# A change to a kernel

A Trainium2 kernel in raw Bass. Each change is traced through the code before it is run; then its result is given, and at the end why.

## The inputs

From the reference program:

~~~python
D_MODEL = 1024
BATCH = 1
SEQ = 1024
DEPTH = 2
DEC_BATCH = 8
DEC_SEQ = 16
PAST_LEN = 256
CHUNK = 64
N_MIXERS = 2
N_S5_LAYERS = (DEPTH + 1) // 2
N_MLSTM_LAYERS = DEPTH // 2
S5_GROUP_CH = 16
S5_GROUPS = D_MODEL // S5_GROUP_CH
S5_STATE = 64
MLSTM_PROJ = 2
MLSTM_INNER = MLSTM_PROJ * D_MODEL
MLSTM_HEADS = 4
MLSTM_HEAD_DIM = MLSTM_INNER // MLSTM_HEADS
MLSTM_CONV = 4
QKV_BLOCK = 4
N_QKV_BLOCKS = MLSTM_INNER // QKV_BLOCK
D_FF = 2816
FFN_CONV = 3
NORM_EPS = 1e-6
LN_EPS = 1e-5
F_BIAS_LO = 3.0
F_BIAS_HI = 6.0
kernel_name = "s5_mlstm_interleaved_streaming_step"
~~~

The reference program's inputs, by name, type and shape:

~~~text
x_prompt: float32 [1, 1024, 1024]
x_sample: float32 [8, 16, 1024]
state_s5_re: float32 [1, 8, 64, 64]
state_s5_im: float32 [1, 8, 64, 64]
state_mlstm_C: float32 [1, 8, 4, 512, 512]
state_mlstm_n: float32 [1, 8, 4, 512]
state_mlstm_m: float32 [1, 8, 4]
state_mlstm_conv: float32 [1, 8, 3, 2048]
state_ffn_conv: float32 [2, 8, 2, 5632]
norm_g: float32 [2, 4, 1024]
s5_A_re: float32 [1, 64, 64]
s5_A_im: float32 [1, 64, 64]
s5_log_dt: float32 [1, 64]
s5_B_re: float32 [1, 64, 64, 16]
s5_B_im: float32 [1, 64, 64, 16]
s5_C_re: float32 [1, 64, 16, 64]
s5_C_im: float32 [1, 64, 16, 64]
s5_D: float32 [1, 1024]
s5_w_glu: float32 [1, 1024, 2048]
mlstm_w_up: float32 [1, 1024, 4096]
mlstm_conv_w: float32 [1, 4, 2048]
mlstm_conv_b: float32 [1, 2048]
mlstm_wq: float32 [1, 512, 4, 4]
mlstm_wk: float32 [1, 512, 4, 4]
mlstm_wv: float32 [1, 512, 4, 4]
mlstm_w_gate: float32 [1, 6144, 8]
mlstm_b_gate: float32 [1, 8]
mlstm_norm_g: float32 [1, 2048]
mlstm_skip: float32 [1, 2048]
mlstm_w_down: float32 [1, 2048, 1024]
ffn_w_up: float32 [2, 1024, 5632]
ffn_conv_w: float32 [2, 3, 5632]
ffn_conv_b: float32 [2, 5632]
ffn_w_down: float32 [2, 2816, 1024]
~~~

## The kernel

This version passes the check below. Parts that the changes do not touch are left out, as marked.

~~~python
from collections import namedtuple
from contextlib import ExitStack
import numpy as np
import concourse.bass as bass
from concourse import mybir
F32 = mybir.dt.float32
F32R = mybir.dt.float32r
I32 = mybir.dt.int32
ALU = mybir.AluOpType
ACT = mybir.ActivationFunctionType
AX = mybir.AxisListType
P = 128
D = 1024
KD = D // P
SEQ, STREAMS, STEPS = 1024, 8, 16
T = SEQ + STREAMS * STEPS
NB = 3
# ... lines 18 to 22 left out
SC = STREAMS * STEPS // L
SH = STEPS // L
PAIRS = GROUPS // 2
BATCH = 8
# ... lines 27 to 30 left out
INNER, HEADS, DH = 2048, 4, 512
IT = INNER // P
HT = DH // P
# ... lines 34 to 40 left out
class Env:
    def __init__(self, nc, outer):
        self.nc, self.outer, self.scope = nc, outer, outer
        self.count, self.held = 0, []
# ... lines 45 to 47 left out
    def at(self, name, shape, where, dt=F32):
        self.count += 1
        return self.nc.alloc_sbuf_tensor_at(f"{name}_{self.count}", list(shape), dt, offset=where)
    def sem(self, name):
        self.count += 1
        handle = self.nc.alloc_semaphore(name=f"{name}_{self.count}")
        self.held.append(handle)
        return handle
# ... lines 56 to 62 left out
class Link:
    def __init__(self, eng, sem):
        self.eng, self.sem, self.n = eng, sem, 0
# ... lines 66 to 71 left out
    env.ident = env.sb("ident", [P, P])
    env.ones = env.sb("ones", [P, P])
    env.cst = env.sb("cst", [P, 4])
# ... lines 75 to 87 left out
    env.eps, env.ln_eps, env.half_pi = env.cst[:, 0:1], env.cst[:, 1:2], env.cst[:, 2:3]
class Chain:
    def __init__(self, eng, sem):
        self.eng, self.sem, self.n = eng, sem, 0
    def mark(self, ins):
        self.n += 1
# ... lines 94 to 100 stand in the diff
SLOTS = SH + 1 + SJ + 1
CW = PC + SC
def s5(env, i, x_dram, h_head, h_rest, outs):
    nc, bank = env.nc, env.bank
    H4, NBAT = 4, PAIRS // 4
    HALVES = 2 * NBAT
    us_d, z_d = env.dram("us_d", [P, D]), env.dram("z_d", [NBAT, P, 8, CW])
    def at(name, shape, where, dt=F32):
        env.count += 1
        return nc.alloc_sbuf_tensor_at(f"{name}_{env.count}", list(shape), dt, offset=where)
    spot, places = S5_BASE, {}
# ... lines 112 to 124 left out
    toep = [at(f"toep{k}", [P, 8, P], pl[w]) for k, w in enumerate(("toep0", "toep1", "ct"))]
# ... lines 126 to 131 left out
    prod = [at(f"prod{k}", [P, 2048], pl[w]) for k, w in enumerate(("t0", "t1", "bar0", "wt0"))]
# ... lines 133 to 136 left out
    wt = [at(f"wt{k}", [P, 2, BATCH, P], w) for k, w in enumerate((pl["wt0"], pl["z0"], pl["z0"] + 8192, pl["bar0"]))]
# ... lines 138 to 151 left out
    last, fin_s = at("last", [P, 2, STREAMS, PAIRS], pl["brow"]), at("fin_s", [P, 2, 2, P], pl["brow"] + 2048)
    fin_p = at("fin_p", [PAIRS, 2, P], pl["w"])
    sem = env.sem
# ... lines 155 to 187 left out
    with nc.Block() as block:
# ... lines 189 to 228 left out
        def _(pool):
            for k, b in enumerate((i["s5_B_re"], i["s5_B_im"])):
# ... lines 231 to 246 left out
            for k in range(4):
                row = slice(32 * k, 32 * k + SC)
                pool.tensor_copy(us[row, :, :, :], us_raw[row, :, :].rearrange("p j (g c) -> p g j c", c=CH)).then_inc(us_laid, 1)
# ... lines 250 to 265 left out
            def rest(b):
                pool.wait_ge(headed, 3 * b + 3)
                for dst, head, tokens in zip(spread_of(h_rest, b), spread_of(h_head, b), tokens_of(b)):
                    m = pool.tensor_tensor(dst, tokens, head.bitcast(F32), ALU.subtract)
# ... lines 270 to 406 left out
        def _(act):
            for k, c in enumerate((i["s5_C_re"], i["s5_C_im"])):
                act.dma_start(crow[:, k, :, :], c[0].rearrange("g c n -> (g c) n").rearrange("(q r) n -> r q n", r=P)).then_inc(c_in, 16)
            for k, h in enumerate((i["state_s5_re"], i["state_s5_im"])):
# ... lines 411 to 449 left out
            for p in range(PAIRS):
                act.wait_ge(summed, p + 1)
                sums = bank[4 + p % 4][:, 0:2 * CW].rearrange("n (r c) -> n r c", r=2)
                act.activation(st[:, :, 0:SH, p, :], sums[:, :, 0:SC].rearrange("n r (h s) -> n r h s", s=STREAMS), ACT.Copy)
                act.activation(st[:, :, SH + 2:, p, :], sums[:, :, SC:].rearrange("n r (j g) -> n r j g", g=SG), ACT.Copy).then_inc(left, 1)
# ... lines 455 to 476 left out
            def heads(b):
                act.wait_ge(z_moved[b % 2], 80 * (b // 2 + 1) + (48 if b == NBAT - 1 else 0))
                act.wait_ge(z_moved_pool[b % 2], 48 * (b // 2 + 1 - (b == NBAT - 1)))
                for dst, tokens in zip(spread_of(h_head, b), tokens_of(b)):
                    act.activation(dst, tokens, ACT.Copy).then_inc(headed, 1)
# ... lines 482 to 497 left out
        def _(dve):
# ... lines 499 to 579 left out
            for n in range(PAIRS // BATCH):
                ps, dst = slice(BATCH * n, BATCH * n + BATCH), bar[n % 2]
# ... lines 582 to 585 left out
                dve.tensor_copy(dst[:, :, :, L - 1, :], bb[:, :, ps, :]).then_inc(barred, 1)
                t = [x[:, 0:BATCH * (L - 1) * CH].rearrange("p (q j c) -> p q j c", j=L - 1, c=CH) for x in (btmp, otmp)]
                by = [bcast(pwr[:, r, :, ps].rearrange("p j q -> p q j"), 3, CH) for r in range(2)]
                for o in range(2):
                    mark(tt(dst[:, o, :, 0:L - 1, :], bcast(bb[:, o, ps, :], 2, L - 1), by[0], ALU.mult))
                    mark(tt(t[o], bcast(bb[:, 1 - o, ps, :], 2, L - 1), by[1], ALU.mult))
                sync()
                for o in range(2):
                    out = dst[:, o, :, 0:L - 1, :]
# ... lines 595 to 637 left out
            def sweep(ps, n):
                row = lambda k: st[:, :, k, ps, :].rearrange("p r q g -> p r (q g)")
# ... lines 640 to 643 left out
                for j in range(1, SJ):
                    advance(row(SH + 1 + j), row(SH + 2 + j), by, kind)
# ... lines 646 to 671 left out
            def sweep_samples():
                row = lambda c: st[:, :, SH - c, :, :].rearrange("p r q s -> p r (q s)")
                kind = prod[1][:, 0:1024].rearrange("p (k r m) -> p k r m", k=2, r=2)
                by = tab[:, :, :, :, :].rearrange("p k r q g -> p k r (q g)")
                for c in range(SH):
                    advance(row(c), row(c + 1), by, kind)
# ... lines 678 to 682 left out
            for k, size in enumerate(PARTS):
# ... lines 684 to 693 left out
            for b in range(NBAT - 2, NBAT):
                dve.wait_ge(headed, 3 * b + 3)
                for dst, head, tokens in zip(spread_of(h_rest, b), spread_of(h_head, b), tokens_of(b)):
                    dve.tensor_tensor(dst, tokens, head.bitcast(F32), ALU.subtract)
PAIRS_PART = [k for k, size in enumerate(PARTS) for _ in range(size // 4)]
def held(eng, counter):
    eng.sem_inc(counter, 1)
class Weights:
    def __init__(self, env):
        self.raw = [env.sb(f"w_raw{k}", [P, D]) for k in range(2)]
        self.head = [env.sb(f"w_head{k}", [P, D], F32R) for k in range(2)]
        self.rest = [env.sb(f"w_rest{k}", [P, D], F32R) for k in range(2)]
        self.landed = [env.sem(f"w_landed{k}") for k in range(2)]
        self.rounded, self.split, self.used = env.sem("w_rounded"), env.sem("w_split"), env.sem("w_used")
        self.freed = env.sem("w_freed")
    def load(self, sp, n, slot, src, first=False):
# ... lines 710 to 713 left out
    def _arrived(self, eng, n, slot, first):
        eng.wait_ge(self.landed[slot], 8 * n + 16 - 8 * slot)
        if not first:
            eng.wait_ge(self.used, n - 1)
    def round(self, act, n, slot, first=False):
        self._arrived(act, n, slot, first)
        act.activation(self.head[slot][:, :], self.raw[slot][:, :], ACT.Copy).then_inc(self.rounded, 1)
    def subtract(self, dve, n, slot, first=False):
# ... lines 722 to 727 left out
def up_tile(pe, env, n, slot, x_head, x_rest, banks):
# ... lines 729 to 731 left out
        for lhs, rhs, first, last in ((w.head, x_head, k == 0, False), (w.head, x_rest, False, False),
                                      (w.rest, x_head, False, k == KD - 1)):
# ... lines 734 to 736 left out
    m.then_inc(w.used, 1)
# ... lines 738 to 740 left out
        env.scope = scope
# ... lines 742 to 759 left out
    head = taps - 1
    return u[:, 0:head + SEQ], u[:, head + SEQ:width].rearrange("p (s t) -> p s t", s=STREAMS)
class Renewal:
    COUNT = STREAMS * HEADS
# ... lines 764 to 777 stand in the diff
    def unit(self, b, n):
        return b * 3 + (n // 2 - 1)
    def half(self, b, n):
# ... lines 781 to 789 stand in the diff
        return whole.rearrange("(p e t) k -> p e t k", e=2, t=2)[:, n % 2, :, :]
    def inside(self, b, n):
        return not isinstance(b, int) or 0 <= 6 * b + n - 2 < self.HALVES
# ... lines 793 to 799 stand in the diff
        sp.dma_start(self.room[n % 2][:, :, :], self.rows_of(self.old, b, n)).then_inc(self.old_in[n % 2], 16)
    def store(self, sp, b, n):
        sp.wait_ge(self.renewed, self.half(b, n) + 1)
        sp.dma_start(self.rows_of(self.new, b, n), self.room[n % 2][:, :, :]).then_inc(self.stored[n % 2], 16)
    def sync(self, sp, b, p, n):
# ... lines 805 to 808 left out
        if self.inside(b, n - 3):
            self.load(sp, b, n - 3)
    def ended(self, sp):
        for k in range(2):
            sp.wait_ge(self.stored[k], 16 * self.COUNT)
# ... lines 814 to 823 stand in the diff
        by = self.decay[:, u:u + 1] if isinstance(u, int) else self.decay[:, bass.ds(u, 1)]
        dve.wait_ge(self.old_in[n % 2], (u + 1) * 16)
        dve.wait_ge(self.grown, self.half(b, n) + 1)
        dve.scalar_tensor_tensor(out=room[:, :, :], in0=room[:, :, :], scalar=by, in1=self.sums[:, :].rearrange("p (t k) -> p t k", t=2),
                                 op0=ALU.mult, op1=ALU.add).then_inc(self.renewed, 1)
# ... lines 829 to 835 left out
FRONT_ROOM = S5_BASE + 69344
class Norm:
    def __init__(self, env, f, x_dram, post, pre, h_head, h_rest, x, sq, wide, small, gathers=0):
        self.env, self.f, self.x_dram, self.post, self.pre = env, f, x_dram, post, pre
        self.h_head, self.h_rest, self.x, self.sq, self.wide = h_head, h_rest, x, sq, wide
        self.root, self.inv = small[0:2], small[2:4]
        sem = env.sem
        self.x_in, self.stored, self.split, self.renewed = ([sem(f"{n}{c}") for c in range(NB)] for n in ("x_in", "stored", "split", "renewed"))
        self.squared, self.summed, self.rooted, self.inverted = (sem(n) for n in ("squared", "summed", "rooted", "inverted"))
        self.widened, self.spread_, self.used = (sem(n) for n in ("widened", "spread", "used"))
        self.scaled, self.headed = (sem(n) for n in ("scaled", "headed"))
        self.gathered, self.gathers = sem("gathered"), gathers
# ... lines 848 to 856 left out
    def store(self, eng, c, k):
        eng.wait_ge(self.renewed[c], k + 1)
        eng.dma_start(self.rows_of(c)[:, 2 * k:2 * k + 2, :], self.x[c][:, 2 * k:2 * k + 2, :]).then_inc(self.stored[c], 16)
    def squares(self, act, g, k0, k1, ready=None, at=0):
        c, r = self.place(g)
        for k in range(k0, k1):
# ... lines 863 to 874 left out
            if r == 1:
                act.wait_ge(self.renewed[c], k + 1)
# ... lines 877 to 892 left out
    def sums(self, pe, g):
# ... lines 894 to 919 left out
    def spread(self, pe, g):
        pe.wait_ge(self.widened, g + 1)
        if g:
            pe.wait_ge(self.used, g)
# ... lines 924 to 934 left out
    def renew(self, eng, g, k):
# ... lines 936 to 938 left out
        eng.tensor_tensor(x, x, self.pair(self.f, k, c), ALU.add).then_inc(self.renewed[c], 1)
    def scale(self, dve, g, k0, k1, rests=False, renews=True):
# ... lines 941 to 955 left out
        if k1 == KD:
            dve.wait_ge(self.scaled, KD * g + KD)
            dve.sem_inc(self.used, 1)
# ... lines 959 to 965 left out
class Setup:
    def __init__(self, env, i, par, m_par, gate_w, stack, m_stack, c, g4):
        self.i, self.env, self.par, self.m_par, self.gate_w = i, env, par, m_par, gate_w
        self.stack, self.m_stack, self.c, self.g4 = stack, m_stack, c, g4
        self.stack_in, self.m_in, self.c_in, self.g_in, self.turned, self.done, self.formed = (env.sem(n) for n in (
            "stack_in", "m_in", "c_in", "g_in", "turned", "done", "formed"))
    def stacks(self, sp):
        i, r = self.i, 0
        for src in (i["state_ffn_conv"][0].rearrange("s h m -> (s h) m"), i["ffn_conv_w"][0], i["ffn_conv_b"][0:1, :]):
# ... lines 975 to 978 left out
        for src in (i["state_mlstm_conv"][0].rearrange("s h m -> (s h) m"), i["mlstm_conv_w"][0], i["mlstm_conv_b"][0:1, :],
                    i["mlstm_norm_g"][0:1, :], i["mlstm_skip"][0:1, :]):
            sp.dma_start(self.m_stack[r:r + src.shape[0], :], src).then_inc(self.m_in, 16)
            r += src.shape[0]
    def cells(self, sp):
        for k, wt in enumerate(("mlstm_wq", "mlstm_wk", "mlstm_wv")):
# ... lines 985 to 991 left out
    def tensor(self, pe):
# ... lines 993 to 995 left out
        for b, (t0, n) in enumerate(self.BATCHES):
# ... lines 997 to 1004 left out
    def vector(self, dve):
        bank, rows = self.env.bank, self.stack.shape[0]
        for b, (t0, n) in enumerate(self.BATCHES):
# ... lines 1008 to 1033 left out
class Glu:
    def __init__(self, env, w_glu, x_head, x_rest, f, gate):
        self.env, self.w, self.f, self.gate = env, env.w, f, gate
        self.x_head, self.x_rest = x_head, x_rest
        self.src = w_glu[0].rearrange("(k p) m -> p k m", p=P)
        self.gated, self.free = env.sem("gated"), env.sem("free")
        env.units += 2 * NB * KD
# ... lines 1041 to 1046 left out
    def tensor(self, pe, i):
        for h in range(2):
# ... lines 1049 to 1051 left out
            products(pe, self.pair(i)[h], self.w, h, self.x_head, self.x_rest, i // KD).then_inc(self.w.used, 1)
    def scalar(self, act, i):
        act.wait_ge(self.w.used, 2 * i + 1)
# ... lines 1055 to 1057 left out
    def vector(self, dve, i):
        dve.wait_ge(self.w.used, 2 * i + 2)
# ... lines 1060 to 1063 left out
class Ffn:
    H = FTAPS - 1
    TAP, BIAS = STREAMS * H, STREAMS * H + FTAPS
    def __init__(self, env, w_up, w_down, par, tails, x_head, x_rest, f, u, cv, a_head, a_rest, renewal=None, rooms_free=None):
        self.renewal, self.rooms_free = renewal, rooms_free
        self.env, self.w, self.banks, self.n0 = env, env.w, [env.bank[0:NB], env.bank[NB:2 * NB]], env.units
        self.up_src = w_up.rearrange("(k p) m -> p k m", p=P)
        self.down_src = w_down.rearrange("(t p) m -> p t m", p=P)
        self.par, self.tails, self.x_head, self.x_rest, self.f = par, tails, x_head, x_rest, f
        self.u, self.cv, self.a_head, self.a_rest = u, cv, a_head, a_rest
        self.ready, self.halo, self.evac, self.saved, self.conved = (env.sem(n) for n in ("ready", "halo", "evac", "saved", "conved"))
        self.gelued, self.acted, self.headed, self.rested = (env.sem(n) for n in ("gelued", "acted", "headed", "rested"))
        self.come, self.upped, self.down, self.added, self.tap, self.closing = (env.sem(n) for n in (
            "come", "upped", "down", "added", "tap", "closing"))
        self.seq = [halo_views(u[k], FTAPS, UW) for k in range(2)]
        self.last = self.n0 + 6 * FBLOCKS - 2
        env.units = self.last + 2
    def tile_of(self, b, k):
        return b * 2 + (k // 2 + FT * (k % 2))
    def at(self, ap, tile, lo, hi):
        return ap[:, tile, lo:hi] if isinstance(tile, int) else \
            ap[:, bass.ds(tile, 1), lo:hi].rearrange("p o r -> p (o r)")
# ... lines 1086 to 1094 left out
    def sync(self, sp):
        w, renewal = self.w, self.renewal
        def body(b, p_, n):
            start = isinstance(b, int) and b == 0
            for k in range(4):
# ... lines 1100 to 1102 left out
                if renewal and not start:
                    renewal.sync(sp, b, p_, k)
            if renewal and start:
                self.rooms_free(sp)
                for k in range(4):
                    renewal.sync(sp, b, p_, renewal.turn_of(b, k))
            if not start:
                downs(b - 1, 1 - p_, n + 4)
        def downs(b, p_, n, first=4):
            for h in range(2):
                rows = self.down_src[:, 2 * b:2 * b + 2, :] if isinstance(b, int) else self.down_src[:, bass.ds(b * 2, 2), :]
                w.load(sp, n + h, h, rows[:, :, 4 * P * h:4 * P * h + 4 * P])
                if renewal:
                    renewal.sync(sp, b + 1, 1 - p_, first + h)
        self.blocks(sp, body)
        downs(FBLOCKS - 1, (FBLOCKS - 1) % 2, self.last, 0)
        if renewal:
            for n in (2, 3):
                renewal.sync(sp, FBLOCKS, FBLOCKS % 2, n)
            renewal.ended(sp)
# ... lines 1123 to 1137 left out
    def first_up(self, pe, k, c, h_ready):
# ... lines 1139 to 1141 left out
        m.then_inc(self.upped if c < NB - 1 else self.w.used, 1)
    def tensor(self, pe):
        w, banks, renewal = self.w, self.banks, self.renewal
        def body(b, par_, n):
            start = isinstance(b, int) and b == 0
            if renewal and start:
                renewal.tensor(pe, b, par_, 2)
            for k in range(2 if start else 0, 4):
                w.ready(pe, n + k)
                for c in range(NB):
# ... lines 1152 to 1160 left out
                    m.then_inc(self.upped if c < NB - 1 else w.used, 1)
                    if renewal and start and (k, c) in ((2, 0), (3, 0), (3, 2)):
                        renewal.tensor(pe, b, par_, k + 1 + (c == 2))
                if renewal and not start:
                    renewal.tensor(pe, b, par_, k)
            if not isinstance(b, int) or b:
                downs(b - 1, 1 - par_, n + 4, b)
        def downs(b, s, n, ups):
            pe.wait_ge(self.headed, b * 2 + 2)
            pe.wait_ge(self.rested, b * 2 + 2)
            for m in range(KD):
                if m % 4 == 0:
                    w.ready(pe, n + m // 4)
                for c in range(NB):
# ... lines 1175 to 1178 left out
                    self.down_products(pe, banks[m % 2][c], s, c, m).then_inc(w.used if m % 4 == 3 and c == NB - 1 else self.down, 1)
                if renewal and m % 4 == 3:
                    renewal.tensor(pe, ups, 1 - s, 4 + m // 4)
# ... lines 1182 to 1191 left out
    def last_down(self, pe, c, m, ring):
# ... lines 1193 to 1200 left out
        ins.then_inc(self.w.used if c == NB - 1 and m % 4 == 3 else self.closing, 1)
    def last_add(self, dve, c, m, ring):
        j = KD * c + m
        if c == NB - 1 and m % 4 == 3:
            dve.wait_ge(self.w.used, self.last + m // 4 + 1)
# ... lines 1206 to 1209 left out
    def scalar(self, act):
# ... lines 1211 to 1222 left out
        def body(b, p_, n):
            start = isinstance(b, int) and b == 0
            if start:
                for c in range(NB):
                    for k in range(2):
                        if c < NB - 1:
                            act.wait_ge(self.upped, 2 * c + k + 1)
                        else:
                            act.wait_ge(w.used, n + (k + 1))
# ... lines 1232 to 1234 left out
            for k in range(4):
                g, i = k % 2, k // 2
                if not start or k >= 2:
# ... lines 1238 to 1241 left out
                    for c in range(NB):
                        if c < NB - 1:
                            act.wait_ge(self.upped, b * (4 * (NB - 1)) + ((NB - 1) * k + c + 1))
                        else:
                            act.wait_ge(w.used, n + (k + 1))
# ... lines 1247 to 1249 left out
                if g == 1:
# ... lines 1251 to 1253 left out
                    if not isinstance(b, int) or b >= 2:
                        act.wait_ge(w.used, n)
# ... lines 1256 to 1260 left out
    def vector(self, dve):
        H, TAP, w, cv, par, seq, f = self.H, self.TAP, self.w, self.cv, self.par, self.seq, self.f
        dve.wait_ge(self.ready, 2)
        def body(b, p_, n):
            start = isinstance(b, int) and b == 0
            for k in range(4):
# ... lines 1267 to 1283 left out
                if self.renewal:
                    self.renewal.vector(dve, b, self.renewal.turn_of(b, k))
# ... lines 1286 to 1296 left out
        def adds(b, n, m0, m1):
            for m in range(m0, m1):
                for c in range(NB):
                    if m % 4 == 3 and c == NB - 1:
                        dve.wait_ge(w.used, n + (m // 4 + 1))
# ... lines 1302 to 1308 left out
                if m % 4 == 3:
                    w.subtract(dve, n + (2 + m // 4), m // 4)
                    if self.renewal:
                        self.renewal.vector(dve, b + 1, 4 + m // 4)
        self.blocks(dve, body)
class Up:
    def __init__(self, env, w_up, par, tails, gate_w, b_gate, x_head, x_rest, xm_d, xc_d, sz_d, gates, u, xm, xc, sz, gs, bg):
        self.env, self.w, self.banks, self.n0 = env, env.w, [env.bank[0:NB], env.bank[NB:2 * NB]], env.units
        env.units += 2 * IT
        self.src = w_up[0].rearrange("(k p) m -> p k m", p=P)
        self.par, self.tails, self.gate_w, self.b_gate, self.x_head, self.x_rest = par, tails, gate_w, b_gate, x_head, x_rest
        self.xm_d, self.xc_d, self.sz_d, self.gates = xm_d, xc_d, sz_d, gates
        self.u, self.xm, self.xc, self.sz, self.gs, self.bg = u, xm, xc, sz, gs, bg
        self.ready, self.evac, self.filled, self.conved, self.silued, self.zed, self.gated, self.tap, self.all_in, self.bias_in = (
            env.sem(n) for n in ("ready", "evac", "filled", "conved", "silued", "zed", "gated", "tap", "all_in", "bias_in"))
        self.copied = env.sem("copied")
        self.x_out = [env.sem(f"x_out{k}") for k in range(2)]
        self.z_out = [env.sem(f"z_out{k}") for k in range(2)]
        self.up, self.us_ = halo_views(u, MTAPS, UM)
        self.acc = [env.bank[6 + c % 2][32 * c:32 * c + 2 * HEADS, 0:TB] for c in range(NB)]
# ... lines 1329 to 1341 left out
    def sync(self, sp):
        w, past = self.w, self.past
        def store(dst, s, sem, out, j, p_):
            sp.wait_ge(sem, j + 1)
            held(sp, w.freed)
            sp.dma_start(dst[j] if isinstance(j, int) else dst[bass.ds(j, 1)].rearrange("o p t -> (o p) t"),
# ... lines 1348 to 1384 left out
    def first_up(self, pe, h, c, h_ready):
# ... lines 1386 to 1388 left out
        if c == NB - 1:
            m.then_inc(self.w.used, 1)
# ... lines 1391 to 1411 left out
    def scalar(self, act):
        w, past, par, xm, xc, sz, banks = self.w, self.past, self.par, self.xm, self.xc, self.sz, self.banks
        def body(j, p_, n, first, last):
            act.wait_ge(w.used, n + 1)
# ... lines 1416 to 1428 left out
            act.wait_ge(w.used, n + 2)
# ... lines 1430 to 1462 left out
def front(env, i, x_head, x_rest, x_res, m_par, gates, tails, m_tails, xm_d, xc_d, sz_d):
# ... lines 1464 to 1473 left out
    a_head = [env.at(f"a_head{k}", [P, 2, T], a, F32R) for k, a in enumerate((A0, A1))]
    a_rest = [env.at(f"a_rest{k}", [P, 2, T], a + 9216, F32R) for k, a in enumerate((A0, A1))]
# ... lines 1476 to 1491 left out
    xm = [env.at(f"xm{k}", [P, T], a) for k, a in enumerate((A0, A0 + 13824))]
    xc = [env.at(f"xc{k}", [P, T], a) for k, a in enumerate((A0 + 4608, U0 + 4736))]
    sz = [env.at(f"sz{k}", [P, T], a) for k, a in enumerate((A0 + 9216, U0 + 9344))]
# ... lines 1495 to 1498 left out
    with nc.Block() as block:
# ... lines 1500 to 1512 left out
        def _(pool):
# ... lines 1514 to 1532 left out
            pool.wait_ge(w.used, ffn_.last)
# ... lines 1534 to 1555 left out
        def _(pe):
            for k in range(steps):
# ... lines 1558 to 1562 left out
                if c and m in (1, 5):
                    norm1.sums(pe, g + m // 4)
# ... lines 1565 to 1570 left out
            norm1.sums(pe, 4)
# ... lines 1572 to 1575 left out
            norm1.sums(pe, 5)
# ... lines 1577 to 1580 left out
            for c in range(NB):
                for m in range(KD):
                    ffn_.last_down(pe, c, m, 6)
                    if (c, m) == (1, 1):
                        norm2.sums(pe, 0)
                    if (c, m) == (1, 3):
                        norm2.spread(pe, 0)
                    if (c, m) == (2, 0):
                        norm2.sums(pe, 1)
                    if (c, m) == (2, 2):
                        norm2.spread(pe, 1)
                        norm2.sums(pe, 2)
# ... lines 1593 to 1598 left out
            norm2.sums(pe, 3)
            norm2.sums(pe, 4)
# ... lines 1601 to 1605 left out
            norm2.sums(pe, 5)
# ... lines 1607 to 1609 left out
            pe.wait_ge(norm2.used, 6)
            up.tensor(pe)
        @block.scalar
        def _(act):
# ... lines 1614 to 1635 left out
            act.wait_ge(w.used, ffn_.last)
# ... lines 1637 to 1725 left out
class Room:
    HEAD = 3 * DH + 2 * P
    def __init__(self, env):
        self.inputs, self.turns = env.sb("inputs", [P, HEADS * self.HEAD]), env.sb("turns", [P, 2 * T])
        self.joins, self.row = env.sb("joins", [P, 4, DH]), env.sb("row", [P, 2 * (DH + 1)])
        self.sc = [env.sb(f"sc{k}", [P, P]) for k in range(4)]
Stage = namedtuple("Stage", "sync gpsimd tensor scalar vector taken number finished bd_made rows_out")
class PromptCell:
    def __init__(self, env, bd, room, gates):
        self.bd = bd
        two = lambda n, shape: [env.sb(f"{n}{k}", shape) for k in range(2)]
        part = lambda n, size: [room.inputs[:, room.HEAD * h + n:room.HEAD * h + n + size] for h in range(HEADS)]
        self.xc, self.xm, self.sz = ([four(a) for a in part(DH * n, DH)] for n in range(3))
        self.row = part(3 * DH, 2 * P)
        self.q, self.kw = ([four(room.turns[:, DH * (2 * n + k):DH * (2 * n + k) + DH]) for k in range(2)] for n in range(2))
        self.t1, self.qa = ([four(room.joins[:, 2 * n + k, :]) for k in range(2)] for n in range(2))
        self.v = [room.row[:, (DH + 1) * k:(DH + 1) * k + DH + 1] for k in range(2)]
        self.e, self.em, self.sc = room.sc[0:2], room.sc[2:4], two("p_sc", [P, P])
        self.h = [four(gates[:, DH * k:DH * k + DH]) for k in range(2)]
        self.stats, self.mv, self.small = two("p_stats", [P, 6]), two("p_mv", [P, 2]), two("p_small", [P, 4])
# ... lines 1746 to 1762 left out
def mlstm_prompt(env, cell, streams, par, rows_d, cols, tri, xm_d, xc_d, sz_d, hs, space, c_out, n_out):
# ... lines 1764 to 1766 left out
    with ExitStack() as scope:
        env.scope = scope
# ... lines 1769 to 1778 left out
        turn = bank[0]
# ... lines 1780 to 1800 left out
        def ge(eng, sem, c, h, times=1, plus=0):
# ... lines 1802 to 1809 left out
        with nc.Block() as block:
            @block.sync
            def _(sp):
                streams.sync(sp)
                def body(c, h):
# ... lines 1815 to 1817 left out
                    for dst, src in ((cell.xc, xc_d), (cell.xm, xm_d), (cell.sz, sz_d)):
                        sp.dma_start(dst[h][:, :, :], src.rearrange("k p t -> p k t")[:, HT * h:HT * h + HT, cut(c)]).then_inc(x_in[h], 16)
                    src = rows_d[h, c] if isinstance(c, int) else rows_d[h, bass.ds(c, 1)].rearrange("o k t -> (o k) t")
                    sp.dma_start(cell.row[h][:, :], src.rearrange("k t -> (k t)").partition_broadcast(P)).then_inc(x_in[h], 16)
# ... lines 1822 to 1883 left out
            def _(act):
                def keys(c, h):
# ... lines 1886 to 1893 left out
                    act.activation(cell.v[y][:, 0:DH], bank[2][:, :], ACT.Copy).then_inc(vcopied, 1)
# ... lines 1895 to 1898 left out
                def body(c, h):
# ... lines 1900 to 1902 left out
                    act.activation(flat(cell.h[y]), wide(5 * h)[:, 0:DH], ACT.Copy, scale=cell.small[y][:, 1:2]).then_inc(rowed, 1)
# ... lines 1904 to 1908 left out
            def _(pool):
# ... lines 1910 to 1913 left out
                def early():
                    for y in range(2):
                        pool.memset(cell.v[y][:, DH:W], 1.0).then_inc(ready, 1)
# ... lines 1917 to 1933 left out
            def _(dve):
# ... lines 1935 to 1937 left out
                def exponents(c, h):
# ... lines 1939 to 1942 left out
                    dve.tensor_scalar(cell.e[y][:, :], cell.row[h][:, 0:P], col(c, 0, h), 0.0, ALU.add, ALU.min).then_inc(exp_in, 1)
# ... lines 1944 to 1959 left out
                def body(c, h):
# ... lines 1961 to 1963 left out
                    dve.tensor_scalar(m[:, 0:1], num[:, DH:W], col(c, 1, h), None, ALU.max).then_inc(bounded, 1)
# ... lines 1965 to 2000 left out
        with ExitStack() as inner:
# ... lines 2002 to 2019 left out
            def store(eng, p):
                for n in range(p, BLOCKS, 2):
                    eng.wait_ge(kept_c[p], n // 2 + 1)
                    eng.dma_start(c_out[0, 0, n // HT, P * (n % HT):P * (n % HT) + P, :], out[n % R]).then_inc(s_c[n % R], 16)
# ... lines 2024 to 2062 left out
def mlstm_streams(env, room, i, f, hs, bd, gates, cols, tri, halos, par, rows_d, xm_d, xc_d, sz_d, vk_d, decay, m_out_p, m_out_s, n_out):
    nc, bank = env.nc, env.bank
    H, SR, NBK, QUAD = HEADS, STREAMS * HEADS, P // QB, STREAMS // 2
    ROOMS, SETS = 4, 4
    last = slice(SEQ, T)
# ... lines 2068 to 2092 left out
    row = room.row[:, 0:H * 2 * P].rearrange("p (h t) -> p h t", h=H)
# ... lines 2094 to 2111 left out
    stacks = [f_flat[0:halos[0][0].shape[2], 0:2 * FT * P],
              room.joins[0:halos[1][0].shape[2], :, :].rearrange("r k t -> r (k t)")]
    batches = [(k, n) for k, (src, tiles, stores) in enumerate(halos) for n in range(tiles // 4)]
# ... lines 2115 to 2120 left out
    number = {job: n for n, job in enumerate(JOBS)}
# ... lines 2122 to 2174 left out
    def sync(sp):
# ... lines 2176 to 2181 left out
        def inputs(h):
            for dst, src in ((xc, xc_d), (xm, xm_d)):
                sp.dma_start(four(dst[h % 2]), src.rearrange("k p t -> p k t")[:, HT * h:HT * h + HT, last]).then_inc(x_in[h % 2], 16)
        def closing_inputs(h):
            for dst, src in ((y_xc, xc_d), (y_sz, sz_d)):
                sp.dma_start(four(dst[h]), src.rearrange("k p t -> p k t")[:, HT * h:HT * h + HT, last]).then_inc(y_in[h], 16)
        for k, wt in enumerate(("mlstm_wq", "mlstm_wk", "mlstm_wv")):
# ... lines 2189 to 2222 left out
    def gpsimd(pool, early):
# ... lines 2224 to 2249 left out
        def halo_stores(k):
            pool.wait_ge(copied, TAILS if k == 0 else len(batches))
            for dst, r in halos[k][2]:
                pool.dma_start(dst, stacks[k][r:r + dst.shape[0], :]).then_inc(halo_out[k], 16)
# ... lines 2254 to 2270 left out
        for h in range(H):
            pool.dma_start(row[:, h, :], rows_d[h, PCH].rearrange("k t -> (k t)").partition_broadcast(P)).then_inc(row_in, 16)
# ... lines 2273 to 2282 left out
        def write(h):
            pool.wait_ge(v_split, h + 1)
            pool.wait_ge(k_split, h + 1)
            for r, parts in enumerate(((v_head, v_head, v_rest), (k_head, k_rest, k_head))):
                for j, part in enumerate(parts):
                    pool.dma_start(vk_d[:, h, j, :, r, :], part[h]).then_inc(wrote, 16)
# ... lines 2289 to 2324 left out
    def tensor(pe, early):
        for n, (k, r) in enumerate(batches):
# ... lines 2327 to 2347 left out
        def keys(h):
# ... lines 2349 to 2351 left out
        def values(h):
# ... lines 2353 to 2373 left out
        def columns():
# ... lines 2375 to 2378 left out
            for k, src in enumerate((t0, keep)):
# ... lines 2380 to 2414 left out
        def turn(n):
            pe.wait_ge(c_in[n % ROOMS], 16 * (n // ROOMS + 1))
            for k in range(HT):
                if n:
                    evicted(pe, n - 1, k)
                else:
                    pe.wait_ge(copied, min(12 + k + 1, len(batches)))
                for t in range(HT):
                    ins = pe.transpose(tile_of(bank[k], t), tile_of(craw[n % ROOMS][t], k), env.ident[:, :])
                ins.then_inc(turned, 1)
# ... lines 2425 to 2438 left out
        keys(0)
        for n in range(SR):
            turn(n)
            if n and n % QUAD == 0:
                meet(n // QUAD - 1)
            if n == 0:
                values(0)
# ... lines 2446 to 2448 left out
            if n == 2:
                keys(1)
                key_rows(1)
            if n == 3:
                values(1)
# ... lines 2454 to 2460 left out
            if n == 6:
                queries(2)
                keys(2)
            if n == 7:
                key_rows(2)
                values(2)
# ... lines 2467 to 2469 left out
            if n == 9:
                queries(3)
                keys(3)
            if n == 10:
                key_rows(3)
                values(3)
# ... lines 2476 to 2501 left out
    def scalar(act):
# ... lines 2503 to 2516 left out
        def keys(h):
# ... lines 2518 to 2564 left out
        keys(0)
        for n in range(SR):
# ... lines 2567 to 2577 left out
            if n == 2:
                keys(1)
                key_rows(1)
            if n == 6:
                queries(2)
                keys(2)
# ... lines 2584 to 2588 left out
            if n == 9:
                queries(3)
                keys(3)
# ... lines 2592 to 2617 left out
    def vector(dve, early):
        link = Link(dve, env.sem("link"))
        tt, ts, stt = dve.tensor_tensor, dve.tensor_scalar, dve.scalar_tensor_tensor
        scale = float(DH) ** -0.5
# ... lines 2622 to 2624 left out
        def values(h):
# ... lines 2626 to 2642 left out
        def exponent(h):
            over(dve, masked_e, h - 1)
            ts(e[h % 2], row[:, h, 0:P], cols[:, PCH, 0, h:h + 1], 0.0, ALU.add, ALU.min).then_inc(exp_in, 1)
# ... lines 2646 to 2696 left out
        for n in range(SR):
# ... lines 2698 to 2700 left out
            if n == 0:
                values(0)
# ... lines 2703 to 2708 left out
            if n == 3:
                values(1)
# ... lines 2711 to 2730 left out
            if n == 7:
                values(2)
# ... lines 2733 to 2746 left out
            if n == 10:
                values(3)
# ... lines 2749 to 2760 left out
            if n == 14:
# ... lines 2762 to 2764 left out
                dve.tensor_copy(decay.rearrange("p (s h) -> p h s", h=H), row[:, :, P + STEPS - 1::STEPS]).then_inc(decayed, 1)
# ... lines 2766 to 2796 left out
            if n == 21:
                key_rest(2)
                last_weights(3)
                for k in range(HT):
                    ins = tt(nn[:, k, :, :], n_view[:, k, :, :].rearrange("p s h -> p h s"), row[:, :, P + STEPS - 1::STEPS], ALU.mult)
# ... lines 2802 to 2844 left out
class Down:
    PAIRS, RING, BANKS = IT // 2, 14, 6
    def __init__(self, env, w_down, hs, hs_rest, f, ring):
        self.env, self.w, self.hs, self.hs_rest, self.f, self.ring = env, env.w, hs, hs_rest, f, ring
        self.src = w_down[0].rearrange("(k p) m -> p k m", p=P)
        self.headed, self.split, self.freed, self.kept = (env.sem(n) for n in ("headed", "split", "freed", "kept"))
        env.units += 2 * NB * KD
# ... lines 2852 to 2860 left out
    def heads(self, act, q):
        if q >= self.RING:
            c, j = divmod(q - self.RING, self.PAIRS)
            if j % 4 == 3:
                act.wait_ge(self.w.used, 2 * (KD * c + KD - 1) + j // 4 + 1)
# ... lines 2866 to 2872 left out
    def tensor(self, pe, i):
        c, m = divmod(i, KD)
        out = self.env.bank[i % self.BANKS]
        for h in range(2):
# ... lines 2877 to 2879 left out
            for j in range(4 * h, 4 * h + 4):
# ... lines 2881 to 2889 left out
                if j % 4 == 3:
                    ins.then_inc(self.w.used, 1)
                elif m == KD - 1:
                    ins.then_inc(self.freed, 1)
    def evict(self, act, i):
        c, m = divmod(i, KD)
        act.wait_ge(self.w.used, 2 * i + 2)
        act.activation(self.f[:, m, TB * c:TB * c + TB], self.env.bank[i % self.BANKS][:, 0:TB], ACT.Copy).then_inc(self.kept, 1)
class Params:
    BATCHES = ((0, 25), (25, 2 * FT - 25))
    def __init__(self, env, srcs, par, stack):
        self.env, self.srcs, self.par, self.stack = env, srcs, par, stack
        self.stack_in, self.turned, self.done = env.sem("stack_in"), env.sem("turned"), env.sem("done")
    def sync(self, sp):
        r = 0
        for src in self.srcs:
            sp.dma_start(self.stack[r:r + src.shape[0], :], src).then_inc(self.stack_in, 16)
            r += src.shape[0]
    def tensor(self, pe):
        bank, rows = self.env.bank, self.stack.shape[0]
        pe.wait_ge(self.stack_in, 16 * len(self.srcs))
        for b, (t0, n) in enumerate(self.BATCHES):
# ... lines 2912 to 2915 left out
    def vector(self, dve):
        rows = self.stack.shape[0]
        for b, (t0, n) in enumerate(self.BATCHES):
            dve.wait_ge(self.turned, b + 1)
            dve.tensor_copy(self.par[:, t0:t0 + n, :].rearrange("p t r -> p (t r)"), self.env.bank[6 + b][:, 0:rows * n]).then_inc(self.done, 1)
class Rows:
# ... lines 2922 to 2926 left out
    def __init__(self, env, norm, tails, rows, stack, y_prompt, y_sample, stores):
        self.env, self.norm, self.tails, self.rows, self.stack, self.stores = env, norm, tails, rows, stack, stores
        self.y = [y_prompt[0], y_sample.rearrange("s j d -> (s j) d")]
        self.turned, self.by_act, self.by_dve, self.stored = (env.sem(n) for n in ("turned", "by_act", "by_dve", "stored"))
# ... lines 2931 to 2938 left out
    def tensor(self, pe, j0, j1):
        ident = self.env.ident
        for j in range(j0, j1):
# ... lines 2942 to 2944 left out
            if j < self.TURNS:
                c, h, r = self.place(j)
                pe.wait_ge(self.norm.renewed[c], 2 * h + 2)
# ... lines 2948 to 2971 left out
    def sync(self, sp):
        for j in range(self.TURNS):
            self.copied(sp, j)
            c, h, r = self.place(j)
            dst = self.y[0][P * r:P * r + P, :] if r < SEQ // P else self.y[1]
            sp.dma_start(dst[:, DH * h:DH * h + DH], self.rows[:, j, :]).then_inc(self.stored, 16)
        for j in range(self.TURNS + self.BATCHES - 2, self.TURNS + self.BATCHES):
            self.copied(sp, j)
        for dst, r in self.stores:
            sp.dma_start(dst, self.stack[r:r + dst.shape[0], :]).then_inc(self.stored, 16)
        sp.wait_ge(self.stored, 16 * (self.TURNS + len(self.stores)))
HS_AT, BACK_ROOM = S5_BASE - 36736, S5_BASE + 68256
RING_AT = BACK_ROOM
X_AT = RING_AT + 2 * Down.RING * 4 * TB
SQ_AT = X_AT + 4 * KD * TB
UV_AT = BACK_ROOM
# ... lines 2988 to 2994 stand in the diff
    par = env.sb("par", [P, 2 * FT, STREAMS * (FTAPS - 1) + FTAPS + 1])
    tails = env.sb("tails", [P, 2 * FT, (STREAMS + 1) * (FTAPS - 1)])
    assert nc.sbuf_base <= BACK_ROOM
    x_head, x_rest = env.at("x_head", [P, KD, T], HS_AT, F32R), env.at("x_rest", [P, KD, T], HS_AT + 4 * KD * T, F32R)
    big = lambda name, a: env.at(name, [P, KD, TB], a)
    pairs = lambda a: [env.at(f"sq{k}", [P, 2, TB], a + 3072 * k) for k in range(3)]
    wides = lambda a: [env.at(f"wide{k}", [P, TB // P, P], a + 1536 * k) for k in range(2)]
    small = [env.at(f"small{k}", [P, TB // P], SMALL_AT + 32 * k) for k in range(4)]
    down = Down(env, i["mlstm_w_down"], hs, env.at("hs_rest", [P, IT, T], HS_AT, F32R), f, env.at("ring", [P, 2 * Down.RING, TB], RING_AT, F32R))
    x_lone, x_far = big("x_lone", X_AT), big("x_far", RING_AT + 4 * TB * 20)
    norm3 = Norm(env, f, x_res, 5, 6, x_head, x_rest, [x_lone, x_lone, x_far], pairs(SQ_AT), wides(SQ_AT + 9216), small, 4)
    params = Params(env, (i["state_ffn_conv"][1].rearrange("s h m -> (s h) m"), i["ffn_conv_w"][1], i["ffn_conv_b"][1:2, :]), par,
                    env.at("stack", [STREAMS * (FTAPS - 1) + FTAPS + 1, 2 * FT * P], X_AT))
    u = [env.at(f"u{k}", [P, UW], UV_AT + 4704 * k) for k in range(2)]
    cv = [env.at(f"cv{k}", [P, T], UV_AT + 9408 + 4608 * k) for k in range(2)]
# ... lines 3010 to 3018 stand in the diff
    out = Rows(env, norm4, tails, rows, env.at("stack", [(STREAMS + 1) * (FTAPS - 1), 2 * FT * P], A1_AT), y_prompt, y_sample,
               ((s_tails.rearrange("s h m -> (s h) m"), 0), (p_tails, STREAMS * (FTAPS - 1))))
    whole = 16 * (KD // 2)
    with nc.Block() as block:
        @block.sync
# ... lines 3024 to 3031 left out
        def _(pool):
# ... lines 3033 to 3040 left out
            pool.wait_ge(norm3.used, 2)
            for k in range(KD // 2):
                norm3.load(pool, 1, k)
            pool.wait_ge(w.used, 4 * KD)
            for k in range(KD // 2):
                norm3.load(pool, 2, k)
# ... lines 3047 to 3052 stand in the diff
                pool.wait_ge(norm3.stored[c], whole)
            pool.wait_ge(w.used, ffn_.last - 2)
            for c in range(NB):
                for k in range(KD // 2):
                    norm4.load(pool, c, k)
# ... lines 3058 to 3062 left out
        def _(pe):
            for k in range(steps):
# ... lines 3065 to 3068 left out
                if c and m in (1, 5):
                    if k == KD + 1:
                        pe.wait_ge(params.done, 2)
                    norm3.sums(pe, 2 * c - 2 + m // 4)
# ... lines 3073 to 3077 left out
            norm3.sums(pe, 4)
# ... lines 3079 to 3083 left out
            norm3.sums(pe, 5)
# ... lines 3085 to 3087 left out
            pe.wait_ge(norm3.used, 2 * NB)
            ffn_.tensor(pe)
            for c in range(NB):
                for m in range(KD):
                    ffn_.last_down(pe, c, m, 4)
                    if (c, m) == (1, 4):
                        pe.wait_ge(renewal.renewed, renewal.HALVES)
                        norm4.sums(pe, 0)
                    if (c, m) == (1, 7):
                        norm4.spread(pe, 0)
                    if (c, m) == (2, 4):
                        norm4.sums(pe, 1)
# ... lines 3100 to 3102 left out
            norm4.sums(pe, 2)
# ... lines 3104 to 3107 left out
        def _(act):
# ... lines 3109 to 3143 left out
            act.wait_ge(w.used, ffn_.last)
            for k in range(2):
                act.wait_ge(renewal.stored[k], 16 * renewal.COUNT)
            out.scalar(act)
        @block.vector
        def _(dve):
# ... lines 3150 to 3214 left out
            for k in range(2):
                dve.wait_ge(renewal.stored[k], 16 * renewal.COUNT)
            out.vector(dve)
def program(nc, i, o):
    (y_prompt, y_sample, p_re, p_im, p_c, p_n, p_m, p_mconv, p_fconv,
     s_re, s_im, s_c, s_n, s_m, s_mconv, s_fconv) = o
    with ExitStack() as outer:
        env = Env(nc, outer)
        env.pair = [outer.enter_context(nc.psum_tensor(f"pair{k}", [P, 1024], F32)) for k in range(4)]
        env.bank = [env.pair[k // 2][:, 512 * (k % 2):512 * (k % 2) + 512] for k in range(8)]
        constants(env)
        env.gains = env.sb("gains", [P, KD, 8])
# ... lines 3227 to 3230 left out
        vk_d = env.dram("vk_d", [STREAMS, HEADS, 3, STEPS, 2, DH])
# ... lines 3232 to 3251 left out
        env.scope = mixer
        f, decay = env.sb("f", [P, KD, T]), env.sb("decay", [P, STREAMS * HEADS])
        passed = outer.enter_context(ExitStack())
        env.scope = passed
        hs = env.sb("hs", [P, IT, T])
        with ExitStack() as scope:
# ... lines 3258 to 3262 left out
            room = Room(env)
            streams = mlstm_streams(env, room, i, f, hs, bd, gates, cols, tri,
                                    ((tails, 2 * FT, [(s_fconv[0].rearrange("s h m -> (s h) m"), 0), (p_fconv[0, 0], STREAMS * (FTAPS - 1))]),
                                     (m_tails, IT, [(s_mconv[0].rearrange("s h m -> (s h) m"), 0), (p_mconv[0, 0], STREAMS * MH)])),
                                    par, rows_d, xm_d, xc_d, sz_d, vk_d, decay[:, :], p_m, s_m, s_n)
            mlstm_prompt(env, PromptCell(env, bd, room, gates), streams, par, rows_d, cols, tri, xm_d, xc_d, sz_d, hs, f, p_c, p_n)
# ... lines 3269 to 3271 left out
        env.scope, env.units = passed, 0
        env.w = Weights(env)
        back(env, i, f, hs, x_res, (i["state_mlstm_C"], s_c, vk_d, decay), y_prompt, y_sample, s_fconv[1], p_fconv[1, 0])
# ... lines 3275 to 3298 left out
    (2, 8, 2, 5632),
]
def kernel(**inputs):
    import numpy as _np
# ... lines 3303 to 3309 stand in the diff
        arrays[f"in_{name}_dram"] = a
        ins[name] = nc.dram_tensor(f"in_{name}_dram", a.shape, _mybir.dt.from_np(a.dtype), kind="ExternalInput").ap()
    for i, shape in enumerate(_OUTS):
        outs.append(nc.dram_tensor(f"out_{i}_dram", shape, _mybir.dt.float32, kind="ExternalOutput").ap())
# ... lines 3314 to 3316 left out
~~~

## The check

Each version is built for the chip and then run in the instruction-level simulator with its race detector on. The run must end, and the outputs must be finite and agree with the reference within bounds. A version can fail by a data race, a semaphore race, a deadlock, NaN or inf, wrong values, a read of memory that it has not written, or a refusal by the build. The simulator fills memory that was never written with NaN and refuses most reads of bytes that still belong to an earlier tile. The race detector takes semaphore waits and drains, with what follows from them, as order. Queue order serves between TensorE's matmuls and transposes, except in the row-tile case below; on another engine it does not order a compute instruction's write after an earlier compute instruction's read, whatever the distance. It also counts as data races, when nothing orders them, two engines on one PSUM bank and 32-partition quadrant, reads included; two matmuls from different row tiles of one tiling mode into one bank and quadrant; and two Pool instructions in which different Q7 cores both read or both write the same 16 partitions, the cores being counted from each operand's start partition. A wait on an engine's compute instruction covers its earlier compute instructions. Most reads of SBUF or PSUM bytes last written under another tensor's name are refused, padding included.

## Change 1, to the kernel above

~~~diff
--- before.py
+++ after.py
@@ -94,7 +94,7 @@
         ins.then_inc(self.sem, 1)
     def sync(self):
         self.eng.wait_ge(self.sem, self.n)
-S5_BASE = 91552
+S5_BASE = 83360
 X_HEAD_AT, X_REST_AT = S5_BASE - 2 * KD * T * 4, S5_BASE - KD * T * 4
 SJ, SG = 16, PC // 16
 PARTS = (16, 16)
@@ -764,14 +764,14 @@
     HALVES = 2 * COUNT
     MARKS = 3
     S3 = 3 * STEPS
-    def __init__(self, env, C_in, c_out, vk_d, decay, room, vk):
-        self.env, self.decay, self.room, self.vk = env, decay, room, vk
+    def __init__(self, env, C_in, c_out, vk_d, decay, room, values, keys):
+        self.env, self.decay, self.room, self.values, self.keys = env, decay, room, values, keys
         self.old = C_in.rearrange("o s h v k -> (o s h) v k")
         self.new = c_out.rearrange("o s h v k -> (o s h) v k")
         self.vk_d = vk_d.rearrange("s h j i m d -> (s h) (j i) (m d)")
         self.old_in, self.stored = ([env.sem(f"{n}{k}") for k in range(2)] for n in ("old_in", "stored"))
         self.vk_in = [env.sem(f"vk_in{k}") for k in range(self.MARKS)]
-        self.grown, self.renewed = env.sem("grown"), env.sem("renewed")
+        self.grown, self.renewed, self.padded = env.sem("grown"), env.sem("renewed"), env.sem("padded")
         self.sums = env.pair[3]
     def turn_of(self, b, k):
         return k + 2 if isinstance(b, int) and b == 0 else k
@@ -781,9 +781,14 @@
         return b * 6 + (n - 2)
     def mark(self, n):
         return self.vk_in[(n // 2 - 1) % self.MARKS]
+    def turn(self, p, n):
+        return (p + n // 2 + 1) % 2
     def row(self, p, n):
-        first = 64 * ((p + n // 2 + 1) % 2)
+        first = 64 * self.turn(p, n)
         return slice(first, first + self.S3)
+    def pad(self, pool):
+        for a in (*self.values, self.keys):
+            pool.memset(a[:, :].bitcast(F32), 0.0).then_inc(self.padded, 1)
     def rows_of(self, a, b, n):
         u = self.unit(b, n)
         whole = a[u] if isinstance(u, int) else a[bass.ds(u, 1)].rearrange("o v k -> (o v) k")
@@ -793,7 +798,9 @@
     def load_parts(self, sp, b, p, n):
         u = self.unit(b, n)
         src = self.vk_d[u] if isinstance(u, int) else self.vk_d[bass.ds(u, 1)].rearrange("o r m -> (o r) m")
-        sp.dma_start(self.vk[self.row(p, n), :, :].bitcast(F32).rearrange("p m d -> p (m d)"), src).then_inc(self.mark(n), 16)
+        row = self.row(p, n)
+        for m, dst in enumerate((self.values[self.turn(p, n)], self.keys)):
+            sp.dma_start(dst[row, :].bitcast(F32), src[:, DH * m:DH * m + DH]).then_inc(self.mark(n), 16)
     def load(self, sp, b, n):
         if not isinstance(b, int) or 6 * b + n - 2 >= 2:
             sp.wait_ge(self.stored[n % 2], self.unit(b, n) * 16)
@@ -814,10 +821,11 @@
     def tensor(self, pe, b, p, n):
         if not isinstance(b, int) or 6 * b + n - 2 > 0:
             pe.wait_ge(self.renewed, self.half(b, n))
-        pe.wait_ge(self.mark(n), (b + ((n // 2 - 1) // self.MARKS + 1)) * 16)
+        pe.wait_ge(self.mark(n), (b + ((n // 2 - 1) // self.MARKS + 1)) * 32)
         for q in range(2):
-            t, row = 2 * (n % 2) + q, self.row(p, n)
-            m = pe.matmul(self.sums[:, DH * q:DH * q + DH], self.vk[row, 0, P * t:P * t + P], self.vk[row, 1, :], start=True, stop=True)
+            t = 2 * (n % 2) + q
+            m = pe.matmul(self.sums[:, DH * q:DH * q + DH], self.values[self.turn(p, n)][:, P * t:P * t + P], self.keys[:, :],
+                          start=True, stop=True)
         m.then_inc(self.grown, 1)
     def vector(self, dve, b, n):
         room, u = self.room[n % 2], self.unit(b, n)
@@ -2988,7 +2996,7 @@
 A0_AT = UV_AT + 18624
 A1_AT = A0_AT + 18432
 C_AT = A1_AT + 20064
-SMALL_AT = C_AT + 12288
+SMALL_AT = C_AT + 14336
 def back(env, i, f, hs, x_res, states, y_prompt, y_sample, s_tails, p_tails):
     nc, w = env.nc, env.w
     steps = NB * KD
@@ -3010,9 +3018,10 @@
     a_head = [env.at(f"a_head{k}", [P, 2, T], a, F32R) for k, a in enumerate((A0_AT, A1_AT))]
     a_rest = [env.at(f"a_rest{k}", [P, 2, T], a + 9216, F32R) for k, a in enumerate((A0_AT, A1_AT))]
     renewal = Renewal(env, *states, [env.at(f"c_room{k}", [P, 2, DH], C_AT + 4096 * k) for k in range(2)],
-                      env.at("vk", [P, 2, DH], C_AT + 8192, F32R))
+                      [env.at(f"values{k}", [P, DH], C_AT + 8192 + 2048 * k, F32R) for k in range(2)],
+                      env.at("keys", [P, DH], C_AT + 12288, F32R))
     ffn_ = Ffn(env, i["ffn_w_up"][1], i["ffn_w_down"][1], par, tails, x_head, x_rest, f, u, cv, a_head, a_rest, renewal,
-               lambda sp: sp.wait_ge(norm3.used, 2 * NB))
+               lambda sp: sp.wait_ge(renewal.padded, 3))
     xs = [big(f"x{c}", HS_AT + 4 * KD * TB * c) for c in range(NB)]
     norm4 = Norm(env, f, x_res, 7, None, None, None, xs, pairs(UV_AT), wides(UV_AT + 9216), small, 2)
     rows = env.at("rows", [P, Rows.TURNS, DH], HS_AT + 4 * KD * T)
@@ -3047,6 +3056,8 @@
             paced(norm3.store, 1, 21)
             for k in range(KD // 2):
                 norm3.store(pool, 2, k)
+            pool.wait_ge(norm3.used, 2 * NB)
+            renewal.pad(pool)
             pool.wait_ge(w.used, 2 * steps)
             ffn_.pool(pool)
             for c in (1, 2):
@@ -3303,7 +3314,7 @@
     import concourse.bacc as _bacc
     from concourse import mybir as _mybir
     from concourse.bass_utils import run_bass_kernel_spmd as _run
-    nc = _bacc.Bacc("TRN2", target_bir_lowering=False, num_devices=1)
+    nc = _bacc.Bacc("TRN2", target_bir_lowering=False, num_devices=1, dynamic_dma_scratch_size=8192)
     arrays, ins, outs = {}, {}, []
     for name in _INS:
         a = _np.ascontiguousarray(inputs[name])
~~~

### Trace

**Step 1. Hunks in order.**
- `S5_BASE` goes from 91552 to 83360, so every address built from it moves down 8192 bytes.
- `Renewal.__init__` takes `values` (two buffers) and `keys` (one) in place of `vk`, and adds the semaphore `padded`.
- `turn(p, n)` is split out of `row`. `pad(pool)` memsets three buffers.
- `load_parts` issues two DMAs, to `values[turn][row]` and `keys[row]`, both on `mark(n)`.
- `tensor` waits for multiples of 32. It now reads all 128 partitions of `values[turn]` and `keys`, and writes PSUM `sums` (pair 3).
- `SMALL_AT` grows to C_AT + 14336, and `back` allocates the new buffers.
- `rooms_free` waits on `padded`. Pool waits on `norm3.used`, then pads.
- The builder gets `dynamic_dma_scratch_size=8192`.

**Step 2. Space.** BACK_ROOM = 83360 + 68256 = 151616. A0 = 170240, A1 = 188672, C_AT = 208736, SMALL_AT = 223072, and the last small tensor ends at 223072 + 128 = 223200. The partition has 229376 bytes. The old end was 229344, so both fit. At the low end, X_HEAD_AT = 83360 - 73728 = 9632, where it was 17824. Constants of about 1.3 KiB above a 16384-byte scratch matched 17824, and above an 8192-byte scratch they match 9632. The move therefore follows the scratch, provided the scratch sits at the bottom, as the old numbers imply. Whether 8 KiB holds every Pool DMA's descriptors cannot be decided from the printed lines; a small doubt stays.

**Step 3. New buffers against old owners.** values0 is 216928..218976, values1 is 218976..221024 and keys is 221024..223072. SMALL_AT begins at 223072, so they touch nothing there. X_AT = 194624, SQ_AT = 206912 and the wides span 216128..219200, so values0 and values1 overlay the norm3 wides. The parameter stack ends at 194624 + 22528 = 217152 and also overlaps values0. Does anything still read these when Pool writes? `pool.wait_ge(norm3.used, 2 * NB)` stands before `renewal.pad(pool)`, and `used` is raised in `scale` only after the spread results were consumed. PE waited on `params.done` before norm3's sums. That closes both overlaps.

**Step 4. Padding.** `pad` makes three memsets, each incrementing `padded` by 1. SP waits for 3 in `rooms_free` before its first `renewal.sync`. The DMAs thus follow the memsets, and PE follows the DMAs through `mark`. Every byte of values0, values1 and keys is written under its own name before a matmul reads it. Rows 48..63 and 112..127 of keys stay zero, and so does the unused half of each values buffer. Could the moved wait hang? Pool needs `norm3.used` at 6, the same event SP waited on before. It waits there ahead of `w.used` at 2 * steps, and nothing printed makes norm3 depend on Pool's later work. No cycle appears.

**Step 5. Semaphore counts.** Unit 0 (b=0, n=2) uses mark 0, and two DMAs bring it to 32. The wait is (0+1)*32 = 32. For b=1, n=0, n//2-1 = -1 gives mark 2 and the wait (1+0)*32 = 32. That is unit 2, mark 2's first load. For b=1, n=2 the wait is 64 on mark 0, unit 3. Each wait is for the total of both loads. Two DMAs of one unit share a semaphore, but only their full sum is waited on. The next use of a mark is three units later. This is sound.

**Step 6. Arithmetic and operands.** For unit 0, turn(0,2) = (0+1+1)%2 = 0, rows 0..47. For unit 1 (n=4), turn = 1, rows 64..111. `values[0][:, P*t:P*t+P]` is [128,128] and keys is [128,512], so the output is [128,512], one bank. Rows 64..111 of values0 are zero, so unit 1's keys contribute zero if finite. The value is right. Both operands are F32R in SBUF, as before.

**Step 7. Who writes keys during the read?** The old matmul read `self.vk[row, ...]`, rows 0..47 or 64..111 only, and the other half was free for the next unit's DMA. The new matmul reads `self.keys[:, :]`. Unit u's two halves, 2u and 2u+1, both read the half owned by unit u+1. What orders that with `sp.dma_start(dst[row, :].bitcast(F32), ...)` for unit u+1? PE waits only on `self.mark(n)`, unit u's own mark, and on `renewed`, which concerns earlier halves. For half 2u, the unit's first, neither implies that the DMA of u+1 has landed. The order would have to come from the other side: SP must issue u+1 only after matmul 2u+1 finished. `load_parts` has no wait of its own.

**Step 8. What SP's own waits can give.** Number a sync call s = 6b+n-2. The printed tail loads half s-3. The last call is (11,3), s = 67, so half 63 must be stored with a lag of at most 4, likely exactly 4. A `store` of half s-4 waits `renewed` at s-3, which proves matmuls only through half s-4. Unit u+1's keys are safe only if half 2u+1 is renewed first, so the parts must be loaded at s ≥ 2u+5, three calls after their own index and after the store. The lines calling `load_parts` are left out, so the exact lag is unseen. If it were that late, no two units' parts would ever be in flight or in use together. Two row halves by `turn` and three `vk_in` marks would then serve nothing. The two separate `values` buffers introduced by this change also point to prefetch during unit u.

**Step 9. A middle trip under prefetch.** Unit 4 occupies rows 0..47. SP issues unit 5's keys into rows 64..111 once unit 3 is finished. PE then runs halves 8 and 9, reading keys rows 0..127. The DMA's write and half 8's PE read of rows 64..111 have no wait between them. Numerically the values zeros mask it, but the race detector looks at accesses, not products. The Trainium skill's DMA page ("DMA: Bandwidth & Descriptors") says that only the full completion count shows data has landed, and no such wait on unit 5's mark stands before unit 4's matmuls.

**Step 10. PSUM.** `tensor` waits `renewed` at half before overwriting `sums`, and DVE waits `grown`. This is unchanged.

**Step 11. Weighing.** Space, padding, counts and values close. The full-height read of the single `keys` buffer against the next unit's load does not close on any printed line, and the double-slot structure suggests the overlap is real. The forecast is a data race on keys. The remaining doubt is the hidden issue point of `load_parts`, with a lesser one on the halved scratch.

Verdict before the run: it fails with a data race (chance of passing: 23 in 100).

### Result

The version failed with a data race.

~~~text
RaceCondition: Single-core race (core 0)
READ(keys_516_17819) without proper synchronization with prior op WRITE(keys_516_17819) that updates vk_in1_522 to 32, but this READ only waited on vk_in1_522 >= 0 since its last clear or decrement (32 increments before that are not counted). The prior op is SDMA packets on HWDGE queue of SP (qSPDynamicHW) engines 0,1,2,3,4,5,6,7,8,9,10,11,12,13,14,15 (#571 on engine 0).
Prior Instruction I-17992 :  SP DMACopy out=[dt.float32@keys_516_17819_set+32768:[[512, 48], [1, 512]]] in=[dt.float32@vk_d_set+49664:[[1024, 48], [1, 512]]] queue=qSPDynamicHW mode=Copy oob_is_err=True cce_op=AluOpType.bypass single_packet=False ant_dge_precooked=True  update:S[vk_in1_522]+=16
Current Instruction I-20556 :  PE Matmult wait:S[vk_in0_521]>=32 out=[dt.float32@pair3_set:[[1024, 128], [1, 512]]] in=[dt.float32r@keys_516_17819_set:[[512, 128], [1, 512]], dt.float32r@values0_514_17817_set:[[512, 128], [1, 128]]] start_tensor_calc=True stop_tensor_calc=True tile_size=(128, 128) tile_position=(0, 0) 
~~~

## Trying a fix

Steps 7 and 9 found it. The WRITE on vk_in1 is unit 1's load into keys from row 64 (32768 / 512). The READ, unit 0's matmul over all 128 rows, waits only for vk_in0 >= 32. A second keys buffer, chosen by turn like values, separates them.

~~~diff
--- before.py
+++ after.py
@@ -788,5 +788,5 @@
         return slice(first, first + self.S3)
     def pad(self, pool):
-        for a in (*self.values, self.keys):
+        for a in (*self.values, *self.keys):
             pool.memset(a[:, :].bitcast(F32), 0.0).then_inc(self.padded, 1)
     def rows_of(self, a, b, n):
@@ -800,5 +800,5 @@
         src = self.vk_d[u] if isinstance(u, int) else self.vk_d[bass.ds(u, 1)].rearrange("o r m -> (o r) m")
         row = self.row(p, n)
-        for m, dst in enumerate((self.values[self.turn(p, n)], self.keys)):
+        for m, dst in enumerate((self.values[self.turn(p, n)], self.keys[self.turn(p, n)])):
             sp.dma_start(dst[row, :].bitcast(F32), src[:, DH * m:DH * m + DH]).then_inc(self.mark(n), 16)
     def load(self, sp, b, n):
@@ -825,5 +825,5 @@
         for q in range(2):
             t = 2 * (n % 2) + q
-            m = pe.matmul(self.sums[:, DH * q:DH * q + DH], self.values[self.turn(p, n)][:, P * t:P * t + P], self.keys[:, :],
+            m = pe.matmul(self.sums[:, DH * q:DH * q + DH], self.values[self.turn(p, n)][:, P * t:P * t + P], self.keys[self.turn(p, n)][:, :],
                           start=True, stop=True)
         m.then_inc(self.grown, 1)
@@ -2997,5 +2997,5 @@
 A1_AT = A0_AT + 18432
 C_AT = A1_AT + 20064
-SMALL_AT = C_AT + 14336
+SMALL_AT = C_AT + 16384
 def back(env, i, f, hs, x_res, states, y_prompt, y_sample, s_tails, p_tails):
     nc, w = env.nc, env.w
@@ -3020,7 +3020,7 @@
     renewal = Renewal(env, *states, [env.at(f"c_room{k}", [P, 2, DH], C_AT + 4096 * k) for k in range(2)],
                       [env.at(f"values{k}", [P, DH], C_AT + 8192 + 2048 * k, F32R) for k in range(2)],
-                      env.at("keys", [P, DH], C_AT + 12288, F32R))
+                      [env.at(f"keys{k}", [P, DH], C_AT + 12288 + 2048 * k, F32R) for k in range(2)])
     ffn_ = Ffn(env, i["ffn_w_up"][1], i["ffn_w_down"][1], par, tails, x_head, x_rest, f, u, cv, a_head, a_rest, renewal,
-               lambda sp: sp.wait_ge(renewal.padded, 3))
+               lambda sp: sp.wait_ge(renewal.padded, 4))
     xs = [big(f"x{c}", HS_AT + 4 * KD * TB * c) for c in range(NB)]
     norm4 = Norm(env, f, x_res, 7, None, None, None, xs, pairs(UV_AT), wides(UV_AT + 9216), small, 2)
~~~

Neighbouring units now load and read different keys buffers, and reuse two units later follows the order that values already needs. Four memsets match the wait for 4, and mark counts stay at 32 per unit. Keys1 ends at 225120 and the small tensors at 225248, below 229376. A later fault that this early race hid, in the left-out load order or the halved scratch, is the remaining risk. Chance of passing: 87 in 100.

The patched version passed the check.

The run confirms the second `keys` buffer, the four memsets and the space total for the check; the version was not run on a chip. The patch cures the fault and keeps the prefetch and the full-height matmuls, for 2048 more bytes per partition. That a buffer is free when it is loaded again two units later rests on the left-out call of `load_parts`; only the passing run bears it out. The forecast's "the small tensors at 225248" is too high: the fourth holds 12 bytes from +96, so its data ends at 225228.

## Why change 1 failed

The rule is the checker's: a matmul's read of bytes that a DMA writes needs a wait that covers the earlier write. Before the change, `self.vk[row, 1, :]` read just the unit's own 48 rows, disjoint from the next unit's load.

On a chip the sums would likely still be right (not run): `pad` keeps the other half of each values buffer at zero, and `keys` there holds padding zeros or finite data, so the raced rows add zero.

The trace in hindsight. Steps 7 and 9 decided it.

Step 2 is false in "ends at 223072 + 128 = 223200": the fourth `small` starts at +96 and holds 12 bytes, so its data ends at 223180, harmlessly. The same slip is in "The old end was 229344", where the data ended at 229324.

Steps 8 and 9 guessed the issue point of `load_parts`, whose call is left out; the first result confirms that unit 1's load is not ordered before unit 0's matmul. The patched version keeps the 8192-byte scratch and the single pad site, so those doubts of steps 2 and 4 are settled for the check.

To carry over. When matmuls over a slice of partitions are widened to the full height with zero padding, check whether the other operand's buffer is still being loaded for the next unit in the newly read rows: zeros in one operand do not order a read of the other.
